# A change to a kernel

A Trainium2 kernel in raw Bass. Each change is traced through the code before it is run; then its result is given, and at the end why.

## The inputs

From the reference program:

~~~python
D_MODEL = 2048
BATCH = 1
SEQ = 128
DEPTH = 1
DEC_BATCH = 1
DEC_SEQ = 512
PAST_LEN = 128
GRID_W = 64
HEAD_DIM = 128
N_DIFF_HEADS = 8
DIFF_QK_DIM = HEAD_DIM // 2
N_GQA_HEADS = 8
N_GQA_KV_HEADS = 2
GQA_GROUP = N_GQA_HEADS // N_GQA_KV_HEADS
MIX_WIDTH = (N_DIFF_HEADS + N_GQA_HEADS) * HEAD_DIM
DIFF_QK_W = N_DIFF_HEADS * 2 * DIFF_QK_DIM
DIFF_V_W = N_DIFF_HEADS * HEAD_DIM
GQA_Q_W = N_GQA_HEADS * HEAD_DIM
GQA_KV_W = N_GQA_KV_HEADS * HEAD_DIM
IN_PROJ_W = 2 * DIFF_QK_W + DIFF_V_W + GQA_Q_W + 2 * GQA_KV_W
N_EXPERTS = 16
CAPACITY_FACTOR = 2
D_EXPERT = D_MODEL // 2
Q_BLOCK = 128
ROPE_THETA = 10000.0
NORM_EPS = 1e-6
N_MOD = 6
kernel_name = "hybrid_diff_gqa_ec_diffusion_step"
~~~

The reference program's inputs, by name, type and shape:

~~~text
x_prompt: float32 [1, 128, 2048]
x_sample: float32 [1, 512, 2048]
c: float32 [1, 2048]
cache_diff_k: float32 [1, 1, 128, 8, 2, 64]
cache_diff_v: float32 [1, 1, 128, 8, 128]
cache_gqa_k: float32 [1, 1, 128, 2, 128]
cache_gqa_v: float32 [1, 1, 128, 2, 128]
c_ctx: float32 [2048]
norm1_g: float32 [1, 2048]
norm2_g: float32 [1, 2048]
w_mod: float32 [1, 2048, 12288]
b_mod: float32 [1, 12288]
w_in: float32 [1, 2048, 4608]
w_out: float32 [1, 2048, 2048]
diff_lambda_q1: float32 [1, 64]
diff_lambda_k1: float32 [1, 64]
diff_lambda_q2: float32 [1, 64]
diff_lambda_k2: float32 [1, 64]
diff_subln_g: float32 [1, 128]
gqa_q_norm_g: float32 [1, 128]
gqa_k_norm_g: float32 [1, 128]
w_router: float32 [1, 2048, 16]
w_expert_gate: float32 [1, 16, 2048, 1024]
w_expert_up: float32 [1, 16, 2048, 1024]
w_expert_down: float32 [1, 16, 1024, 2048]
final_norm_g: float32 [2048]
~~~

## The kernel

This version passes the check below. Parts that the changes do not touch are left out, as marked.

~~~python
import math
from contextlib import ExitStack
import numpy as np
import concourse.bass as bass
from concourse import mybir
from concourse.alu_op_type import AluOpType as ALU
F32 = mybir.dt.float32
F32R = mybir.dt.float32r
BF16 = mybir.dt.bfloat16
U32 = mybir.dt.uint32
ACT = mybir.ActivationFunctionType
AX = mybir.AxisListType.X
P = 128
D = 2048
KC = D // P
LAT, CTX = 512, 128
TOK = LAT + CTX
NT = TOK // P
TL = LAT // P
PAST = 128
NB = 512
HD = 128
DH, GH, KVH = 8, 8, 2
# ... lines 24 to 27 left out
NE = 16
DE = 1024
CL, CX = 2 * LAT // NE, 2 * CTX // NE
CAP = CL + CX
EPS = 1e-6
LAM_INIT = 0.8 - 0.6 * math.exp(-0.3 * 0)
GRID_W = 64
DQ = HD // 2
SLOT = 2048
HALF = 1024
RING_A, RING_B, RING_M, RING_O = 4, 2, 2, 4
# ... lines 39 to 44 left out
XCH = 24
CXP = 32
ROW_PAD = 16
# ... lines 48 to 52 left out
PARTS = [(0, 2), (2, 4), (6, 4), (10, 4), (14, 2)]
# ... lines 54 to 87 left out
TURNED = [2, 0, 3, 1]
# ... lines 89 to 98 left out
    at, after = {}, []
# ... lines 100 to 115 left out
def make_steps():
# ... lines 117 to 120 left out
    def parts_of_rows(i, *splits):
        k0, size = PARTS[i]
# ... lines 123 to 214 left out
def build(nc, a, laid, outs):
    (x_prompt, x_sample, cvec, cache_dk, cache_dv, cache_gk, cache_gv, c_ctx, norm1_g, norm2_g, w_mod, b_mod,
     lq1, lk1, lq2, lk2, subln_g, qn_g, kn_g, w_router, final_g) = a
    y_prompt, y_sample, new_dk, new_dv, new_gk, new_gv = outs
    rope, w_mod_q, w_in_b, w_out_b, w_expert = laid
    ctx = ExitStack()
    with ctx:
        def sb(name, shape, dt=F32):
            return ctx.enter_context(nc.sbuf_tensor(name, shape, dt))
        def sem(name):
            return ctx.enter_context(nc.semaphore(name))
        acc_d = nc.dram_tensor("acc_d", [TOK, D], F32, kind="Internal").ap()
# ... lines 227 to 229 left out
        mod_d = nc.dram_tensor("mod_d", [2, 2, D], F32, kind="Internal").ap()
        H0 = 0
# ... lines 232 to 235 left out
        W0 = R0 + RING_B * SLOT
# ... lines 237 to 251 left out
        UNIT_AT = [R0 + NB, L0 + SLOT, L0 + 3 * SLOT, K0, K0 + 2 * SLOT, L0 - SLOT]
        E_AT = [u + SLOT * i for u in UNIT_AT for i in range(2)]
# ... lines 254 to 260 left out
        def at(off, *dims):
            v = arena[:, off:off + int(np.prod(dims))]
            if len(dims) == 2:
                v = v.rearrange("p (a b) -> p a b", a=dims[0])
            elif len(dims) == 3:
                v = v.rearrange("p (a b c) -> p a b c", a=dims[0], b=dims[1])
            elif len(dims) == 4:
                v = v.rearrange("p (a b c d) -> p a b c d", a=dims[0], b=dims[1], c=dims[2])
            return v
# ... lines 270 to 311 left out
        junkD = at(W0 + 4608, NB // 2).bitcast(BF16)
        wr = at(W0 + 4864, KC, NE)
        wrm = at(W0 + 5120, KC, 2, NE)
        logit = at(W0 + 5632, NT, NE)
        aff = at(W0 + 5712, NT, NE)
        tail_T = [at(W0 + 6304, NB)] + [at(W0 + 2048 + NB * i, NB) for i in range(3)] + [at(H0 + 6928, NB)]
        r_rows = at(W0 + 1280, NT, P)
        x1_cols = bass.AP(tensor=arena[:, :].tensor, offset=arena[:, Q0:END].offset,
                          ap=[[END, P], [1, (NT - 1) * D + P], [P, KC]])
        by_kind = at(W0 + 6816 + P, 3, NE)
        assert W0 + 6816 + P + 3 * NE <= E_LAST
        assert 6304 + NB <= 6816 and 2048 + 3 * NB <= 4096 and 1280 + NT * P <= 2048
        oT_hi, oT_lo = [parts_D["oT_hi"][i] for i in HI_AT], parts_D["oT_lo"]
        xs = at(H0, D + ROW_PAD)
        xsP = at(W0 + 4096, D)
        xstage = at(H0 + 2064, KC, CAP)
        xL = at(H0 + 3344, KC, CL)
        xC = at(H0 + 4368, KC, CXP)
        sg = [at(W0 + NB, NB), at(W0 + 2 * NB, NB), at(W0 + 6400, NB)]
        hid = [at(W0 + 3 * NB, DE // 4), at(W0 + 3 * NB + DE // 4, DE // 4), at(W0 + 6144, DE // 4)]
        assert W0 + 6400 + NB <= E_LAST
        FIRST = [(0, 2, 3), (2, 4, 7), (6, 6, 4), (12, 4, 5)]
        hT = [at(H0 + 6928 + DE // 4 * g, 8, 32) for g in range(3)]
# ... lines 335 to 344 stand in the diff
        sublnT = sb("sublnT", [P, 1])
        bmodT = sb("bmodT", [P, 96])
        cT = sb("cT", [P, KC, 32])
        ctmp = sb("ctmp", [P, 32])
        pick = sb("pick", [P, 64])
        modT = sb("modT", [P, 6, 2, KC])
        A1 = sb("A1", [P, 2, KC])
        A2 = sb("A2", [P, 2, KC])
        lams = sb("lams", [P, 2])
        lame = sb("lame", [P, 2])
        neglam = sb("neglam", [P, 1])
        mhalf = sb("mhalf", [P, 8])
        ssx = sb("ssx", [P, NT])
        rstd = sb("rstd", [P, NT])
        ssg = sb("ssg", [P, NT, 4])
        rg = sb("rg", [P, NT, 4])
        mx = sb("mx", [P, 2])
        nmax = sb("nmax", [P, 4, 2])
        ssum = sb("ssum", [P, 4, 2])
        rsum = sb("rsum", [P, 4, 2])
        coef = sb("coef", [P, 1])
        sso = sb("sso", [P, 2, DH])
        ro = sb("ro", [P, 2, DH])
        ss2 = sb("ss2", [P, NT, 4])
        ms2 = sb("ms2", [P, NT])
        rstd2 = sb("rstd2", [P, NT])
        rstdP = sb("rstdP", [P, NT, ROW_PAD])
        cst2 = sb("cst2", [2, 2 * NE])
        ones = at(W0 + 6816, P)[0:2]
        cstB = sb("cstB", [P, 2, NE])
        lmax = sb("lmax", [P, NT])
        affT = at(E_LAST + NB, LAT // 2)[0:4 * NE, :]
        vals = at(W0 + LAT, CL)[0:4 * NE, :]
        idx = at(W0 + LAT + CL, CL)[0:4 * NE, :].bitcast(U32)
        idxf = at(W0 + LAT + 2 * CL, CL)[0:4 * NE, :]
        slots = at(W0 + LAT + 3 * CL, 2, 2, NE)[0:CL]
        later = at(W0 + LAT + 4 * CL, NE)[0:CL, :]
        moved = at(W0 + LAT + 4 * CL + NE, NE)[0:CL, :]
        flip = at(W0 + LAT + 5 * CL, CL)[0:CL, :]
        aff32 = at(W0 + 1024, TL, 2 * NE)
        assert LAT + 6 * CL <= 1024 and 2 * NE <= CL and 4 * NE == CL
# ... lines 386 to 393 stand in the diff
            return ps[:, 512 * i:512 * (i + n)]
        c_in = sem("c_in")
        mod_landed = [sem(f"mod_landed{i}") for i in range(PLACES + RING_M)]
        w_landed = [sem(f"w_landed{i}") for i in range(RING_B)]
        out_landed = [sem(f"out_landed{i}") for i in range(RING_O)]
        mod_used = sem("mod_used")
        mod_done = sem("mod_done")
        mac_done = [sem(f"mac_done{v}") for v in range(2)]
# ... lines 402 to 418 left out
        xused = sem("xused")
# ... lines 420 to 423 left out
        x_in = [sem(f"x_in{t}") for t in range(NT)]
# ... lines 425 to 487 left out
        cols_ready = sem("cols_ready")
        acc_stored = sem("acc_stored")
        raw_stored = sem("raw_stored")
        early_stored = sem("early_stored")
        r_stored = sem("r_stored")
        fg_in = sem("fg_in")
        g2_in = sem("g2_in")
        gathered = sem("gathered")
        xs_scaled = sem("xs_scaled")
# ... lines 497 to 503 stand in the diff
        hT_ready = sem("hT_ready")
        con_out = sem("con_out")
        con_taken = sem("con_taken")
        half_taken = sem("half_taken")
        row_free = sem("row_free")
        y_taken = sem("y_taken")
        gcol_ready = sem("gcol_ready")
        rows_ready = sem("rows_ready")
        scattered = sem("scattered")
        f_squared = sem("f_squared")
        fms_ready = sem("fms_ready")
        frstd_ready = sem("frstd_ready")
        y_ready = sem("y_ready")
# ... lines 517 to 523 left out
        def slot_e(j):
            return E_AT[j % RING_E]
# ... lines 526 to 584 left out
        def unit(u):
# ... lines 586 to 588 left out
            scale = (DQ if j < DH else HD) ** -0.5
# ... lines 590 to 629 left out
        def _(sp):
            sp.dma_start(vrows[0:16, :], cvec.rearrange("o (k p) -> (o k) p", p=P)).then_inc(c_in, 16)
            sp.dma_start(vrows[16:32, :], c_ctx.rearrange("(k p) -> k p", p=P)).then_inc(c_in, 16)
            for t in range(NT):
                sp.dma_start(xrows[:, t, :], x_dram(t)).then_inc(x_in[t], 16)
# ... lines 635 to 666 left out
            for cols, src in ((slice(DH * HD, VW), gv_d), (slice(0, NB), dv_d)):
                sp.dma_start(V[:, 0:TL, cols], src[0:LAT, :].rearrange("(t p) c -> p t c", p=P)).then_inc(v_in, 16)
                sp.dma_start(V[:, NT, cols], src[LAT:TOK, :]).then_inc(v_in, 16)
# ... lines 670 to 677 left out
            for t in range(NT):
                sp.dma_start(x1[:, t, :], x_dram(t)).then_inc(x_in[t], 16)
# ... lines 680 to 686 left out
            for u in range(RING_U, XCH // 2):
                sp.wait_ge(xused, 2 * (u - RING_U) + 2)
                unit_e(0, u)
            with sp.Fori(1, NE - 1) as e:
                for u in range(XCH // 2):
                    sp.wait_ge(xused, e * XCH + (2 * (u - RING_U) + 2))
                    unit_e(e, u)
            def sums_back(t):
                sp.dma_start(finals[t], acc_d[P * t:P * (t + 1), :]).then_inc(x_in[t], 16)
            for u in range(XCH // 2):
                if u == XCH // 2 - TL:
                    sp.wait_ge(scattered, 16 * (NE - 1))
# ... lines 699 to 701 left out
                sp.wait_ge(xused, (NE - 1) * XCH + (2 * (u - RING_U) + 2))
                unit_e(NE - 1, u)
            sums_back(TL)
            for t in range(NT):
                sp.wait_ge(y_ready, t + 1)
# ... lines 707 to 710 left out
            sp.wait_ge(scattered, 16 * (NE + 1))
        @block.tensor
        def _(pe):
# ... lines 714 to 717 left out
            def four_scored(u):
                _, _, comps, _, _, _ = unit(u)
                qs, ks = slice(P * TL, P * NT), slice(LAT + PAST, LAT + PAST + CTX)
                for i, j in enumerate(four_heads(u)):
                    for c in range(comps):
                        rows = slice(0, HD) if comps == 1 else slice(DQ * c, DQ * (c + 1))
# ... lines 724 to 726 left out
            def scores(u):
# ... lines 728 to 739 left out
                for n, (c, lo, hi) in enumerate(parts):
                    if n == 5:
                        pe.wait_ge(tail_scored, TAILS[u])
                    rows = slice(0, HD) if comps == 1 else slice(DQ * c, DQ * (c + 1))
# ... lines 744 to 749 left out
            for step in STEPS:
# ... lines 751 to 756 left out
                elif kind == "cvec":
                    pe.wait_ge(c_in, 32)
                    b = xp_bank(transposes_before(step))
                    pe.transpose(b[:, 0:32], vrows[:, :], ident[0:32, 0:32]).then_inc(xp_done, 1)
                elif kind == "vectors":
                    pe.wait_ge(small_in, 16 * N_SMALL)
                    b = xp_bank(transposes_before(step))
                    pe.transpose(b[:, 0:33], grows[:, :], ident[0:33, 0:33]).then_inc(xp_done, 1)
                elif kind == "bmod":
                    b = xp_bank(transposes_before(step))
                    pe.transpose(b[:, 0:96], brows[:, :], ident[0:96, 0:96]).then_inc(xp_done, 1)
# ... lines 768 to 796 left out
                elif kind == "mod":
# ... lines 798 to 805 left out
                    if n < N_MODA and size == 4:
# ... lines 807 to 812 left out
                        mm.then_inc(mod_used if k < size - 1 else mod_done, 1)
                        continue
                    for c in range(4):
                        x, w = cT[:, 2 * k + c % 2, :], quarter_views(n)[:, 2 * (c % 2) + 1 - c // 2, :]
                        mm = pe.matmul(bank(5)[32 * c:32 * (c + 1), :], x, w, start=(k == 0), stop=(k == size - 1),
                                       skip_group_check=True)
                    mm.then_inc(mod_used if k < size - 1 else mod_done, 1)
# ... lines 820 to 937 left out
            def raw_transposes(n, t):
# ... lines 939 to 942 left out
                rows = by_pairs(x1[:, t, NB * n:NB * (n + 1)])
# ... lines 944 to 946 left out
            def router(n, pair):
                tiles = [t for t in (2 * pair, 2 * pair + 1) if t < NT]
                pe.wait_ge(rt_taken, NT * n + tiles[-1] + 1)
                for r in range(2):
                    for g in range(2 * len(tiles)):
                        t, c = tiles[g // 2], 2 * r + g % 2
                        mm = pe.matmul(bank(7)[32 * g:32 * (g + 1), P * pair:P * (pair + 1)],
                                       wrm[:, 4 * n + c].rearrange("p v e -> p (v e)"),
                                       turned_piece(n, t)[:, P * c:P * (c + 1)], start=False, stop=(n == 3 and r == 1),
                                       skip_group_check=True)
                mm.then_inc(logits_done, len(tiles))
            for i in range(32):
# ... lines 959 to 965 left out
                for t, j in turns:
# ... lines 967 to 971 left out
                    ts, cs = slice(P * t, P * (t + 1)), slice(NB * j, NB * (j + 1))
# ... lines 973 to 1024 left out
            for t in range(TL):
                half = slice(2 * NE * (t // 2), 2 * NE * (t // 2 + 1))
                mm = pe.matmul(bank(1)[half, P * (t % 2):P * (t % 2 + 1)], aff32[:, t, :], ident[:, :], start=True, stop=True,
                               skip_group_check=True)
# ... lines 1029 to 1037 left out
            for n, what in ((0, idxf), (1, vals)):
                for half, rows in ((1, high), (0, low)):
                    mm = pe.matmul(bank(3)[0:CL, NE * (2 * half + n):NE * (2 * half + n + 1)], what, rows, start=True, stop=True,
                                   skip_group_check=True)
# ... lines 1042 to 1048 left out
            pe.matmul(bank(4)[0:CL, 0:2 * NE], flip, slots[:, 1].rearrange("p n e -> p (n e)"), start=True, stop=True,
                      skip_group_check=True).then_inc(route_turned, 1)
            for _ in range(22):
                pe.matmul(bank(0)[:, 0:P], ident[:, :], ident[:, :], start=True, stop=True, skip_group_check=True)
            pe.wait_ge(cols_ready, 2)
            pe.wait_ge(cols_ready, 3)
            pe.matmul(bank(7)[0:NE, 3 * P:3 * P + CAP], off_of[:, :], ident[0:CAP, 0:CAP], start=True, stop=True,
                      skip_group_check=True).then_inc(route_turned, 1)
# ... lines 1057 to 1065 left out
            def landed(e, u):
                pe.wait_ge(xlanded[u % RING_U], e * (16 * (XCH // RING_E)) + 16 * (u // RING_U + 1))
# ... lines 1068 to 1082 left out
            def context_pair(i):
# ... lines 1084 to 1086 left out
                mm.then_inc(xused, 2)
            def down_round(b, qs, w_four, f):
                for q, g in enumerate(qs):
                    mm = pe.matmul(bank(b)[32 * q:32 * q + 32, :], hT[g][:, f, :], w_four[q], start=f == 0, stop=f == 7,
                                   skip_group_check=True)
# ... lines 1092 to 1099 left out
            def expert(e, first):
# ... lines 1101 to 1115 left out
                pe.wait_ge(y_taken, e + 1)
# ... lines 1117 to 1125 left out
                pe.wait_ge(con_taken, e + 1)
                for f in range(3):
                    context_down(f).then_inc(xused, 1)
                for f in range(3, 8):
                    if f % 2 == 0:
                        landed(e, 8 + f // 2)
                    mm = context_down(f)
                    if f == 7:
                        mm.then_inc(con_out, 1)
                    latent_down(f, 0)
                    latent_down(f, 1).then_inc(xused, 1)
# ... lines 1137 to 1144 stand in the diff
            act.activation(ctmp[:, :], vecT[:, 0:32], ACT.Exp, scale=-1.0).then_inc(silu_exp, 1)
            def take(i):
                act.wait_ge(xp_done, i + 1)
                return bank(6 + i % 2)
            def block_out(b):
                o = ORDER.index(b)
                former = [x for x in ORDER[:o] if x in ROWS_BLOCKS]
                keys = len([x for x in ORDER[:o] if x in KEY_BLOCKS])
                stored = len([x for x in ORDER[:o] if x in (8, 4)])
                for t in range(NT):
                    act.wait_ge(proj_done, NT * o + t + 1)
                    if b == 5:
                        act.activation(V[:, t if t < TL else NT, NB:2 * NB], bank(t), ACT.Copy).then_inc(proj_taken, 1)
                        continue
                    if former:
                        act.wait_ge(xp_done, transposes_before(("rows", former[-1], t)) + 1)
# ... lines 1161 to 1164 left out
                    act.activation(prow[:, t, :], bank(t), ACT.Copy).then_inc(proj_taken, 1)
# ... lines 1166 to 1171 left out
            def exps(u):
                t, j, comps, keys, _, scale = unit(u)
# ... lines 1174 to 1176 left out
                if is_four(u):
                    act.activation(four_probs(u), four_probs(u), ACT.Exp, scale=scale).then_inc(exp_done, 1)
                    return
                for c in range(comps):
                    ins = act.activation(E[:, u % 2, c, 0:keys], S_ps(u, c, keys), ACT.Exp,
                                         bias=nmax[:, u % 4, c:c + 1], scale=scale,
                                         accum_out=ssum[:, u % 4, c:c + 1])
                ins.then_inc(exp_done, 1)
            for step in STEPS:
# ... lines 1186 to 1192 left out
                elif kind == "sq":
                    t = step[1]
                    act.wait_ge(x_in[t], 16)
                    if t > 0:
                        act.wait_ge(x_squared, t)
                    act.activation(junkA, xrows[:, t, :], ACT.Square, accum_out=ssx[:, t:t + 1]).then_inc(x_squared, 1)
# ... lines 1199 to 1204 left out
                elif kind == "modcopy":
# ... lines 1206 to 1212 left out
                    act.activation(mstage[:, 0:n], bank(5)[:, 0:n], ACT.Copy).then_inc(mod_copied, 1)
                elif kind == "split":
# ... lines 1215 to 1219 left out
                    act.activation(w_hi, raw, ACT.Copy).then_inc(w_hi_ready, 1)
# ... lines 1221 to 1249 left out
                elif kind == "cache":
# ... lines 1251 to 1253 left out
                    act.activation(kT[:, h0:h0 + n, LAT:LAT + PAST], b[:, 0:n * HD].rearrange("p (h t) -> p h t", h=n),
                                   ACT.Copy).then_inc(xp_taken[i % 2], 1)
            def take_ot(i, b):
                t, r = OT_LIST[i]
                act.wait_ge(ot_done, i + 1)
                at_ = TURNED.index(r)
                dst = oT[:, 4 * at_:4 * at_ + 4, P * t:P * (t + 1)]
                src = b.rearrange("p (h t) -> p h t", h=4)
                if r < 2:
                    act.activation(dst, src, ACT.Copy, scale=sublnT[:, 0:1]).then_inc(ot_taken, 1)
                else:
                    act.activation(dst, src, ACT.Copy).then_inc(ot_taken, 1)
            def take_diff(u):
# ... lines 1267 to 1274 left out
                else:
                    act.activation(orow_of(t)[:, j, :], O_ps, ACT.Copy, scale=rsum[:, u % 4, 0:1]).then_inc(diff_taken, 1)
            def high_out(i):
# ... lines 1278 to 1282 left out
                act.activation(w_hi, raw, ACT.Copy).then_inc(wo_hi, 1)
            def high_head(e):
                act.activation(oT_hi[e][:, :], oT[:, e, :], ACT.Copy).then_inc(o_hi, 1)
# ... lines 1286 to 1314 left out
            act.dma_start(G1, mod_d[0].partition_broadcast(P)).then_inc(g1_in, 16)
# ... lines 1316 to 1324 left out
            def squares(n, tiles):
                for t in tiles:
# ... lines 1327 to 1330 left out
                    act.activation(junkD, x1[:, t, NB * n:NB * (n + 1)], ACT.Square,
                                   accum_out=ss2[:, t, n:n + 1]).then_inc(x1_squared, 1)
            def take_raw(i):
# ... lines 1334 to 1338 left out
                act.activation(turned_piece(n, t), bank(5 + i % 2), ACT.Copy).then_inc(rt_taken, 1)
            def store_rows(n):
                cols = slice(NB * n, NB * (n + 1))
                for dst in (x1_d, acc_d):
# ... lines 1343 to 1359 left out
            act.wait_ge(gathered, 16)
            for k0, n, _ in FIRST:
                cols = slice(P * k0, P * (k0 + n))
                act.activation(xsP[0:CAP, cols].rearrange("c (i r p) -> c i r p", r=2, p=P), by_pairs(xs[0:CAP, cols]), ACT.Copy,
                               scale=xs[0:CAP, D:D + 1]).then_inc(xs_scaled, 1)
            act.wait_ge(cols_ready, 2)
            act.wait_ge(route_turned, 2)
            act.dma_start(fgB, final_g.partition_broadcast(P)).then_inc(fg_in, 16)
# ... lines 1368 to 1403 stand in the diff
                return v.rearrange("o (k p) -> (o k) p", p=P)
            pool.memset(ident[:, :], 0.0).then_inc(ident_half, 1)
            pool.wait_ge(ident_half, 1)
            pool.affine_select(out=ident[:, :], in_=ident[:, :], compare_op=ALU.not_equal, fill=1.0, base=0,
                               pattern=[[-1, P]], channel_multiplier=1).then_inc(ident_ready, 1)
            pool.memset(mhalf[:, :], -0.5).then_inc(const_ready, 1)
            pool.dma_start(brows[:, :], rows16(b_mod)).then_inc(small_in, 16)
            pool.dma_start(grows[0:16, :], rows16(norm1_g)).then_inc(small_in, 16)
# ... lines 1412 to 1417 left out
            def power(out, in_, n, done):
                exponent = mhalf[:, 0:n] if isinstance(n, int) else mhalf[:, 0:n[1]].unsqueeze(1).broadcast_to([P, *n])
                pool.tensor_tensor(out, in_, exponent, ALU.pow).then_inc(done, 1)
            for t in range(NT):
                pool.wait_ge(ms_ready, t + 1)
                power(rstd[:, t:t + 1], ssx[:, t:t + 1], 1, rstd_ready)
# ... lines 1424 to 1434 left out
            pool.dma_start(gains[:, 0, :], qn_g[0].partition_broadcast(P)).then_inc(rope_in, 16)
            pool.dma_start(gains[:, 1, :], kn_g[0].partition_broadcast(P)).then_inc(rope_in, 16)
            for i, v in enumerate((lq1, lq2, lk1, lk2)):
                pool.dma_start(lamv[:, i // 2, i % 2, :], v[0].partition_broadcast(P)).then_inc(rope_in, 16)
# ... lines 1439 to 1448 left out
            for i, m in enumerate((2, 5)):
                for v in range(2):
                    pool.dma_start(mod_d[i, v:v + 1, :], b_mod[0:1, m * D:(m + 1) * D]).then_inc(bias_in, 16)
# ... lines 1452 to 1517 left out
            power(rstd2[:, :], ms2[:, :], NT, rstd2_ready)
            pool.wait_ge(rstd2_ready, 1)
            pool.tensor_copy(r_rows, rstd2[:, :].unsqueeze(2).broadcast_to([P, NT, P])).then_inc(rstd2_ready, 1)
# ... lines 1521 to 1526 left out
            pool.affine_select(out=flip, in_=flip, compare_op=ALU.not_equal, fill=1.0, base=1 - CL,
                               pattern=[[1, CL]], channel_multiplier=1).then_inc(flip_ready, 1)
# ... lines 1529 to 1532 left out
            pool.wait_ge(cols_ready, 1)
            pool.sem_inc(row_free, 1)
            pool.indirect_dma_start(xs[0:CAP, :], None, x1_d[:, :],
                                    bass.IndirectOffsetOnAxis(ap=idxC[:, 0:1], axis=0)).then_inc(gathered, 16)
            pool.wait_ge(acc_stored, N_STORED)
            pool.wait_ge(rt_taken, 4 * NT)
            pool.wait_ge(x1_squared, 4 * NT)
            for t in range(NT):
                pool.tensor_copy(x1[:, t, 3 * NB:D], tail_T[t]).then_inc(x_placed, 1)
            for e in range(NE - 1):
                pool.wait_ge(rows_ready, e + 1)
                pool.indirect_dma_start(acc_d[:, :], bass.IndirectOffsetOnAxis(ap=idxC[:, e:e + 1], axis=0),
                                        xrow_out[0:CAP, :], None, compute_op=ALU.add).then_inc(scattered, 16)
# ... lines 1546 to 1565 stand in the diff
            def link(ins):
                steps[0] += 1
                ins.then_inc(dve_step, 1)
                dve.wait_ge(dve_step, steps[0])
            def bc(v, n, axis=1):
                shape = list(v.shape)
                shape.insert(axis, n)
                return v.unsqueeze(axis).broadcast_to(shape)
# ... lines 1574 to 1578 left out
            def mean_squares(b):
                W, h = (KVH * HD, KVH) if b == 8 else (NB, NB // HD)
                for t in range(NT):
# ... lines 1582 to 1586 left out
                    ins = dve.tensor_reduce(ssg[:, t, 0:h], rz[:, 0:W].rearrange("p (h d) -> p h d", h=h), AX, ALU.add)
                    link(ins)
                dve.tensor_scalar(ssg[:, :, 0:h], ssg[:, :, 0:h], 1.0 / HD, EPS, ALU.mult, ALU.add).then_inc(rowms_ready, 1)
            def shape_rows(b, t):
# ... lines 1591 to 1596 left out
                if b >= 6:
# ... lines 1598 to 1602 left out
                    if t == TL:
                        dve.tensor_tensor(v3, v3, bc(gains[:, 1 if b == 8 else 0, :], h), ALU.mult).then_inc(roped, 1)
# ... lines 1605 to 1664 left out
            def maxima(u):
                t, j, comps, keys, _, scale = unit(u)
# ... lines 1667 to 1674 left out
                dve.tensor_scalar(nmax[:, u % 4, 0:comps], mx[:, 0:comps], -scale, None, ALU.mult).then_inc(max_done, 1)
# ... lines 1676 to 1709 left out
            for step in STEPS:
# ... lines 1711 to 1730 left out
                elif kind == "xn":
                    t = step[1]
                    dve.wait_ge(x_squared, t + 1)
                    dve.tensor_scalar(ssx[:, t:t + 1], ssx[:, t:t + 1], 1.0 / D, EPS, ALU.mult, ALU.add).then_inc(ms_ready, 1)
# ... lines 1735 to 1761 left out
                elif kind == "lam":
                    link(dve.tensor_tensor(lamv[:, 0], lamv[:, 0], lamv[:, 1], ALU.mult))
                    dve.tensor_reduce(lams[:, :], lamv[:, 0], AX, ALU.add).then_inc(lam_sum, 1)
# ... lines 1765 to 1767 left out
                elif kind == "cols":
                    mi, i = step[1], transposes_before(step)
                    m = GROUPS[mi]
                    size = PARTS[mi][1] if mi < len(PARTS) else 4
# ... lines 1772 to 1774 left out
                    if mi < len(PARTS):
                        k0 = PARTS[mi][0]
                        ks = slice(k0, k0 + size)
# ... lines 1778 to 1837 left out
            def head_squares(t, r):
# ... lines 1839 to 1844 left out
                dve.tensor_scalar(sso[:, v, hs], sso[:, v, hs], 1.0 / HD, EPS, ALU.mult, ALU.add).then_inc(oms_ready, 1)
            def head_norms(t, r):
# ... lines 1847 to 1849 left out
                dve.tensor_tensor(od, od, bc(ro[:, t // TL, hs], HD, 2), ALU.mult).then_inc(onorm_ready, 1)
# ... lines 1851 to 1882 left out
            def residual(n):
                for t in range(NT):
                    i = NT * n + t
                    if n == 0:
                        dve.wait_ge(x_in[t], 32)
# ... lines 1888 to 1912 left out
            for i in range(32):
# ... lines 1914 to 1931 left out
                if i == 1:
                    dve.wait_ge(wr_in, 16)
                    for v in range(2):
                        dve.tensor_tensor(wrm[:, :, v, :], wr[:, :, :], bc(A2[:, v, :], NE, 2), ALU.mult).then_inc(router_w, 1)
# ... lines 1936 to 1950 left out
            dve.tensor_scalar(ms2[:, :], ms2[:, :], 1.0 / D, EPS, ALU.mult, ALU.add).then_inc(ms2_ready, 1)
# ... lines 1952 to 1955 left out
            dve.tensor_copy(rstdP[:, :, :], bc(rstd2[:, :], ROW_PAD, 2)).then_inc(ms2_ready, 1)
# ... lines 1957 to 1963 left out
            dve.tensor_tensor(logit[:, :, :], logit[:, :, :], bc(lmax[:, :], NE, 2), ALU.subtract).then_inc(route_ready, 1)
# ... lines 1965 to 1982 left out
            dve.tensor_copy(slots.rearrange("p h n e -> p (h n e)"), bank(3)[0:CL, 0:4 * NE]).then_inc(route_ready, 1)
# ... lines 1984 to 1987 left out
            turned = bank(4)[0:CL, 0:2 * NE]
            dve.scalar_tensor_tensor(out=later, in0=turned[:, 0:NE], scalar=float(LAT // 2), in1=slots[:, 0, 0, :],
# ... lines 1990 to 1993 left out
            dve.tensor_copy(idxC[0:CL, 0:NE], later).then_inc(cols_ready, 1)
            dve.tensor_copy(gateC[CL:CAP, :], bank(2)[CL:CAP, NE:2 * NE])
            dve.tensor_scalar(idxC[0:CX, NE:NE + 1], bank(2)[0:CX, 3 * NE - 1:3 * NE], -float(P), None, ALU.add)
            dve.tensor_tensor(gateC[0:CL, :], turned[:, NE:2 * NE], slots[:, 0, 1, :], ALU.max).then_inc(cols_ready, 1)
            dve.wait_ge(cols_ready, 2)
            dve.wait_ge(out_done, 4 * NT)
            link(dve.tensor_copy(row_of[:, :], idxC[:, 0:NE]))
            link(dve.tensor_scalar(tile_of[:, :], row_of[:, :], float(P), None, ALU.is_ge))
            for t in range(2, NT):
                link(dve.scalar_tensor_tensor(out=tile_of[:, :], in0=row_of[:, :], scalar=float(P * t), in1=tile_of[:, :],
                                              op0=ALU.is_ge, op1=ALU.add))
            dve.scalar_tensor_tensor(out=off_of[:, :], in0=tile_of[:, :], scalar=float(D - P), in1=row_of[:, :],
                                     op0=ALU.mult, op1=ALU.add).then_inc(cols_ready, 1)
            dve.wait_ge(route_turned, 6)
            dve.tensor_copy(offs[:, :], bank(7)[0:NE, 3 * P:3 * P + CAP]).then_inc(route_ready, 1)
            lat, con = slice(0, CL), slice(CL, CAP)
            kinds = ((0, lat), (1, con))
            def scaled(k0, n, b):
                src = bank(b)[:, 0:n * CAP].rearrange("p (k c) -> p k c", k=n)
                for v, cs in kinds:
                    ins = dve.tensor_tensor(xstage[:, k0:k0 + n, cs], src[:, :, cs],
                                            bc(A2[:, v, k0:k0 + n], cs.stop - cs.start, 2), ALU.mult)
# ... lines 2016 to 2022 stand in the diff
                    for c in range(2):
                        cs = slice(DE // 4 * c, DE // 4 * (c + 1))
                        ins = dve.tensor_tensor(hid[g][64 * c:64 * (c + 1), :], bank(g)[0:64, cs], sg[g][0:64, cs], ALU.mult)
                    ins.then_inc(hid_ready, 1)
                    dve.wait_ge(hid_ready, e * 3 + (g + 1))
                    dve.transpose(hT[g].rearrange("p b i -> p (b i)"), hid[g]).then_inc(hT_ready, 1)
                dve.tensor_copy(gcol[:, :], gateC[:, bass.ds(e, 1)]).then_inc(gcol_ready, 1)
            def next_rows(e):
                dve.wait_ge(x_gathered, e + 1)
                for v, cs in kinds:
                    ins = dve.tensor_tensor(xstage[:, :, cs], xstage[:, :, cs], bc(A2[:, v, :], cs.stop - cs.start, 2), ALU.mult)
                ins.then_inc(t1_scaled, 1)
                dve.wait_ge(t1_scaled, e + 2)
                dve.wait_ge(xused, e * XCH + 16)
                shifted(slice(0, KC)).then_inc(xsT_ready, 3)
            def gather_columns(e):
                for c in range(0, CAP, 8):
                    _, places = nc.values_load_multi_w_load_instructions(
                        bass.at_runtime_partition(offs[0:1, c:c + 8], e + 1), engines=[mybir.EngineType.DVE], min_val=0,
                        max_val=(NT - 1) * D + P - 1,
                        skip_runtime_bounds_check_because="places of the top-k's indices, all below the number of tokens")
                    for i, place in enumerate(places):
                        ins = dve.tensor_copy(xstage[:, :, c + i:c + i + 1],
                                              x1_cols[:, bass.ds(place, 1), :].rearrange("p o k -> p k o"))
                ins.then_inc(x_gathered, 1)
            def expert_turn(e):
# ... lines 2049 to 2053 left out
                for n in range(2, 4):
                    ins = dve.tensor_copy(xrow_out[CL:CAP, NB * n:NB * (n + 1)], bank(6)[CXP * n:CXP * n + CX, :])
                ins.then_inc(con_taken, 1)
                dve.wait_ge(gcol_ready, e + 1)
                dve.wait_ge(con_taken, e + 2)
                for h, taken, at_least in ((0, half_taken, e + 1), (1, y_taken, e + 2)):
                    cs = slice(2 * NB * h, 2 * NB * (h + 1))
                    dve.wait_ge(taken, at_least)
                    ins = dve.scalar_tensor_tensor(out=xrow_out[0:CAP, cs], in0=xrow_out[0:CAP, cs], scalar=gcol[:, 0:1],
# ... lines 2063 to 2070 stand in the diff
                if g == len(FIRST) - 1:
                    ins.then_inc(t1_scaled, 1)
                    dve.wait_ge(t1_scaled, 1)
                else:
                    link(ins)
                ins = shifted(slice(k0, k0 + n))
                if g != 2:
                    ins.then_inc(xsT_ready, 1)
            dve.wait_ge(x_placed, NT)
            dve.wait_ge(route_turned, 2)
            for t in (TL, *range(TL)):
                x_k = x1[:, t, :].rearrange("p (k c) -> p k c", k=KC)
                r_t = bank(6)[:, P * t:P * (t + 1)] if t < TL else bank(3)[:, 2 * P:3 * P]
                dve.tensor_tensor(x_k, x_k, bc(r_t, KC), ALU.mult).then_inc(x_normed, 1)
# ... lines 2085 to 2090 stand in the diff
                dve.wait_ge(f_squared, t + 1)
                dve.tensor_scalar(ssf[:, t:t + 1], ssf[:, t:t + 1], 1.0 / D, EPS, ALU.mult, ALU.add).then_inc(fms_ready, 1)
            def final_scale(t, cols=slice(0, D)):
# ... lines 2094 to 2099 stand in the diff
            for t in range(TL):
# ... lines 2101 to 2132 stand in the diff
    cols = []
    for dim in (DQ, HD):
        sec = dim // 2
        inv = (10000.0 ** (-np.arange(0, sec, 2, dtype=np.float32) / sec)).astype(np.float32)
        ang = np.stack([row[:, None] * inv, col[:, None] * inv], axis=1)
        sign = np.array([-1.0, 1.0], np.float32)[None, None, :, None]
        both = np.stack([ang, ang], axis=2)
        cols += [np.cos(both).reshape(LAT, dim), (np.sin(both) * sign).reshape(LAT, dim)]
    return np.concatenate(cols, axis=1).astype(np.float32)
def by_quarters(w):
    v = np.asarray(w)[0, :, 0:2 * D].reshape(KC, P, 2, KC, P)
    chunks = []
    for k0, size in PARTS:
        rows = 8 // size
        part = v[:, :, :, k0:k0 + size].reshape(KC // rows, rows, P, 2, P * size)
        chunks.append(part.transpose(0, 2, 1, 3, 4).reshape(KC // rows, P, 4, NB))
    return np.ascontiguousarray(np.concatenate(chunks))
def by_blocks(w):
    rows, cols = np.asarray(w).shape[1:]
    v = np.asarray(w)[0].reshape(rows // (4 * P), 4, P, cols // NB, NB)
    return np.ascontiguousarray(v.transpose(3, 0, 2, 1, 4)).reshape(rows // (4 * P) * (cols // NB), P, 4, NB)
def by_units(gate, up, down):
    first = [np.asarray(w)[0].reshape(NE, KC // 2, P, 1, 2 * DE) for w in (gate, up)]
    last = np.asarray(down)[0].reshape(NE, DE // P // 2, 2, P, D).transpose(0, 1, 3, 2, 4)
    return np.ascontiguousarray(np.concatenate([np.concatenate(first, axis=3), last], axis=1)).reshape(NE, -1, P, 2 * D)
# ... lines 2158 to 2163 left out
def kernel(**inputs):
# ... lines 2165 to 2180 left out
    outs = [nc.dram_tensor(f"out_{i}", s, F32, kind="ExternalOutput").ap() for i, s in enumerate(_OUTS)]
# ... lines 2182 to 2184 left out
~~~

## The check

Each version is built for the chip and then run in the instruction-level simulator with its race detector on. The run must end, and the outputs must be finite and agree with the reference within bounds. A version can fail by a data race, a semaphore race, a deadlock, NaN or inf, wrong values, a read of memory that it has not written, or a refusal by the build. The simulator fills memory that was never written with NaN and refuses most reads of bytes that still belong to an earlier tile.

## Change 1, to the kernel above

~~~diff
--- before.py
+++ after.py
@@ -335,10 +335,17 @@
         row_of, tile_of, off_of = [at(H0 + 7696 + NE * i, NE)[0:CAP, :] for i in range(3)]
         offs = at(H0 + 7744, CAP)[0:NE, :].bitcast(U32)
         xrow_out = at(H0 + 4880, D)
+        HB = D // 2
+        sum_lat, sum_con = at(H0, HB), at(H0 + HB, NB)
+        end_lat, end_con = at(H0 + 4880, HB), at(H0 + 4880 + HB, NB)
+        g2_lat, g2_con = at(W0 + 4096, HB), at(W0 + 4096 + HB, NB)
+        pair_lat, pair_con, pick_lat, pick_con = [at(W0 + 5632 + P * i, P) for i in range(4)]
+        fg_lat, fg_con = at(W0 + 2048, HB), at(W0 + 2048 + HB, NB)
         assert 4880 + D <= 6928 and L0 - SLOT == H0 + 8192
         G2 = at(W0 + 2048, D)
         fgB = at(E_LAST, D)
         junkF = at(E_AT[1], D)
+        last_tile = at(E_AT[2], D)
         finals = [x1[:, t, :] for t in range(NT)]
         ident = sb("ident", [P, P])
         vecT = sb("vecT", [P, 65])
@@ -386,8 +393,11 @@
         gateC = sb("gateC", [CAP, NE])
         idxC = sb("idxC", [CAP, NE + 1], U32)
         gcol = sb("gcol", [CAP, 1])
+        idx_end = sb("idx_end", [P, 3], U32)
+        gate_end = sb("gate_end", [P, 2])
+        row_gate = sb("row_gate", [CAP, 2])
         ssf = sb("ssf", [P, NT])
-        ssr, rrow = ms2[0:CAP, 0:2], ms2[0:CAP, 2:3]
+        ssr, r_end = ms2[:, 0:3], ms2[:, 3:5]
         rf = sb("rf", [P, NT])
         ps = ctx.enter_context(nc.psum_tensor("ps", [P, 8 * 512], F32))
         def bank(i, n=1):
@@ -497,7 +507,9 @@
         t1_done = sem("t1_done")
         t1_scaled = sem("t1_scaled")
         xsT_ready = sem("xsT_ready")
-        xC_zero = sem("xC_zero")
+        g2_spread = sem("g2_spread")
+        tile_weighted = sem("tile_weighted")
+        sums_paired = sem("sums_paired")
         lat_done = sem("lat_done")
         sig_done = sem("sig_done")
         hid_ready = sem("hid_ready")
@@ -1137,8 +1149,17 @@
             pe.wait_ge(route_ready, 5)
             gathered_transposes((0, 1))
             expert(0, True)
+            pe.wait_ge(cols_ready, 4)
+            for i, picked in enumerate((pick_lat, pick_con)):
+                pe.matmul(bank(7)[:, 2 + 2 * i:4 + 2 * i], picked[0:CAP, :], row_gate[:, :], start=True, stop=True,
+                          skip_group_check=True)
             with pe.Fori(1, NE) as e:
                 expert(e, False)
+            pe.wait_ge(f_squared, NT + 2)
+            pe.matmul(bank(7)[:, 0:1], pair_lat, ssr[:, 0:1], start=True, stop=False, skip_group_check=True)
+            pe.matmul(bank(7)[:, 0:1], pair_lat, ssr[:, 1:2], start=False, stop=True, skip_group_check=True).then_inc(sums_paired, 1)
+            pe.wait_ge(f_squared, NT + 3)
+            pe.matmul(bank(3)[:, 0:1], pair_con, ssr[:, 2:3], start=True, stop=True, skip_group_check=True).then_inc(sums_paired, 1)
         @block.scalar
         def _(act):
             was_taken(act, 0)
@@ -1368,36 +1389,56 @@
             act.wait_ge(g2_stored, 64)
             act.wait_ge(x_placed, NT)
             act.dma_start(G2[0:CL, :], mod_d[1, 0].partition_broadcast(CL)).then_inc(g2_in, 16)
-            act.dma_start(G2[CL:CAP, :], mod_d[1, 1].partition_broadcast(CX)).then_inc(g2_in, 16)
+            act.dma_start(G2[CL:CL + CXP, :], mod_d[1, 1].partition_broadcast(CXP)).then_inc(g2_in, 16)
             act.sem_inc(y_taken, 1)
             def final_squares(t):
                 act.wait_ge(x_in[t], 48)
                 if t > 0:
                     act.wait_ge(f_squared, t)
                 act.activation(junkF, finals[t], ACT.Square, accum_out=ssf[:, t:t + 1]).then_inc(f_squared, 1)
-            for e in range(NE):
+            def hidden(e):
                 for g in range(3):
                     if g < 2:
                         act.wait_ge(lat_done, 2 * e + g + 1)
                     else:
                         act.wait_ge(xused, e * XCH + 16)
                     act.activation(sg[g][0:64, :], bank(g)[64:128, :], ACT.Silu).then_inc(sig_done, 1)
+            for e in range(NE - 1):
+                hidden(e)
                 if e > 0:
                     act.wait_ge(scattered, 16 * e)
-                if e == NE - 1:
-                    for t in range(NT):
-                        final_squares(t)
                 act.wait_ge(con_out, e + 1)
                 for n in range(2):
                     act.activation(xrow_out[CL:CAP, NB * n:NB * (n + 1)], bank(6)[CXP * n:CXP * n + CX, :], ACT.Copy)
                 act.wait_ge(xused, e * XCH + 24)
                 act.activation(xrow_out[0:CL, 0:2 * NB], bank(4, 2)[0:CL, :], ACT.Copy).then_inc(half_taken, 1)
                 act.activation(xrow_out[0:CL, 2 * NB:4 * NB], bank(4, 2)[CL:2 * CL, :], ACT.Copy).then_inc(y_taken, 1)
+            lat, con = slice(0, CL), slice(CL, CL + CXP)
             for h in range(2):
-                act.wait_ge(rows_ready, NE + h)
-                act.wait_ge(f_squared, NT + h)
-                act.activation(junkF[0:CAP, 0:2 * NB], xrow_out[0:CAP, 2 * NB * h:2 * NB * (h + 1)], ACT.Square,
-                               accum_out=ssr[:, h:h + 1]).then_inc(f_squared, 1)
+                act.activation(g2_lat[CL * h:CL * (h + 1), :], G2[lat, HB * h:HB * (h + 1)], ACT.Copy)
+            for n in range(4):
+                ins = act.activation(g2_con[CXP * n:CXP * (n + 1), :], G2[con, NB * n:NB * (n + 1)], ACT.Copy)
+            ins.then_inc(g2_spread, 1)
+            act.wait_ge(g2_spread, 1)
+            act.wait_ge(rows_ready, NE - 1)
+            act.wait_ge(fg_in, 16)
+            for h in range(2):
+                act.activation(fg_lat[CL * h:CL * (h + 1), :], fgB[CL * h:CL * (h + 1), HB * h:HB * (h + 1)], ACT.Copy)
+            for n in range(4):
+                ins = act.activation(fg_con[CXP * n:CXP * (n + 1), :], fgB[CXP * n:CXP * (n + 1), NB * n:NB * (n + 1)], ACT.Copy)
+            ins.then_inc(g2_spread, 1)
+            hidden(NE - 1)
+            act.wait_ge(scattered, 16 * (NE - 1))
+            for t in range(NT):
+                final_squares(t)
+            act.wait_ge(f_squared, NT)
+            act.wait_ge(tile_weighted, 1)
+            act.wait_ge(frstd_ready, NT)
+            act.activation(finals[TL], last_tile, ACT.Copy, scale=rf[:, TL:TL + 1]).then_inc(y_ready, 1)
+            for i, rows in enumerate((end_lat[:, 0:NB], end_lat[:, NB:HB], end_con)):
+                act.wait_ge(rows_ready, NE + i)
+                act.wait_ge(f_squared, NT + i)
+                act.activation(junkF[:, 0:NB], rows, ACT.Square, accum_out=ssr[:, i:i + 1]).then_inc(f_squared, 1)
         @block.gpsimd
         def _(pool):
             def rows16(v):
@@ -1546,20 +1587,25 @@
                 pool.wait_ge(scattered, 16 * (e + 1))
                 pool.sem_inc(row_free, 1)
             pool.wait_ge(xs_scaled, len(FIRST))
-            pool.indirect_dma_start(xs[0:CAP, 0:D], None, acc_d[:, :],
-                                    bass.IndirectOffsetOnAxis(ap=idxC[:, NE - 1:NE], axis=0)).then_inc(gathered, 16)
+            pool.wait_ge(cols_ready, 5)
+            pool.indirect_dma_start(sum_lat, None, acc_d.rearrange("t (h d) -> (t h) d", h=2),
+                                    bass.IndirectOffsetOnAxis(ap=idx_end[:, 0:1], axis=0)).then_inc(gathered, 16)
+            pool.indirect_dma_start(sum_con, None, acc_d.rearrange("t (n d) -> (t n) d", n=4),
+                                    bass.IndirectOffsetOnAxis(ap=idx_end[:, 1:2], axis=0)).then_inc(gathered, 16)
             for t in range(NT):
                 pool.wait_ge(fms_ready, t + 1)
                 power(rf[:, t:t + 1], ssf[:, t:t + 1], 1, frstd_ready)
-            pool.wait_ge(fms_ready, NT + 1)
-            pool.tensor_tensor(rrow, ssr[:, 0:1], mhalf[0:CAP, 0:1], ALU.pow).then_inc(frstd_ready, 1)
-            pool.wait_ge(rows_ready, NE + 2)
+            for i in range(2):
+                pool.wait_ge(fms_ready, NT + 1 + i)
+                power(r_end[:, i:i + 1], r_end[:, i:i + 1], 1, frstd_ready)
+            pool.wait_ge(rows_ready, NE + 3)
             pool.wait_ge(y_out, 16 * TL)
-            pool.indirect_dma_start(y_sample[0], bass.IndirectOffsetOnAxis(ap=idxC[0:CL, NE - 1:NE], axis=0),
-                                    xrow_out[0:CL, :], None).then_inc(scattered, 16)
+            pool.indirect_dma_start(y_sample[0].rearrange("t (h d) -> (t h) d", h=2),
+                                    bass.IndirectOffsetOnAxis(ap=idx_end[:, 0:1], axis=0), end_lat, None).then_inc(scattered, 16)
+            pool.wait_ge(rows_ready, NE + 4)
             pool.wait_ge(c_out, 16)
-            pool.indirect_dma_start(y_prompt[0], bass.IndirectOffsetOnAxis(ap=idxC[0:CX, NE:NE + 1], axis=0),
-                                    xrow_out[CL:CAP, :], None).then_inc(scattered, 16)
+            pool.indirect_dma_start(y_prompt[0].rearrange("t (n d) -> (t n) d", n=4),
+                                    bass.IndirectOffsetOnAxis(ap=idx_end[:, 2:3], axis=0), end_con, None).then_inc(scattered, 16)
         @block.vector
         def _(dve):
             steps = [0]
@@ -2016,7 +2062,10 @@
                 return ins
             def shifted(ks):
                 dve.tensor_tensor(xL[:, ks, :], xstage[:, ks, lat], bc(modT[:, 3, 0, ks], CL, 2), ALU.add)
-                return dve.tensor_tensor(xC[:, ks, 0:CX], xstage[:, ks, con], bc(modT[:, 3, 1, ks], CX, 2), ALU.add)
+                n = ks.stop - ks.start
+                twice = xstage[:, ks, con].unsqueeze(2).broadcast_to([P, n, CXP // CX, CX])
+                shift = modT[:, 3, 1, ks].unsqueeze(2).unsqueeze(3).broadcast_to([P, n, CXP // CX, CX])
+                return dve.tensor_tensor(xC[:, ks, :].rearrange("p k (r c) -> p k r c", c=CX), twice, shift, ALU.add)
             def expert_hidden(e):
                 for g in range(3):
                     dve.wait_ge(sig_done, e * 3 + (g + 1))
@@ -2063,8 +2112,6 @@
                                                    in1=G2[0:CAP, cs], op0=ALU.mult, op1=ALU.mult)
                 ins.then_inc(rows_ready, 1)
             dve.sem_inc(con_taken, 1)
-            dve.memset(xC[:, :, :], 0.0).then_inc(xC_zero, 1)
-            dve.wait_ge(xC_zero, 1)
             for g, (k0, n, b) in enumerate(FIRST):
                 dve.wait_ge(t1_done, g + 1)
                 ins = scaled(k0, n, b)
@@ -2085,6 +2132,17 @@
             dve.wait_ge(g2_in, 32)
             dve.wait_ge(x_normed, NT)
             dve.wait_ge(route_ready, 5)
+            dve.tensor_copy(row_gate[:, 0:1], idxC[:, NE - 1:NE])
+            dve.tensor_copy(row_gate[:, 1:2], gateC[:, NE - 1:NE])
+            for picked, rows, size in ((pick_lat, lat, CL), (pick_con, con, CX)):
+                same = ident[0:CAP, rows].unsqueeze(1).broadcast_to([CAP, P // size, size])
+                dve.tensor_copy(picked[0:CAP, :].rearrange("p (g q) -> p g q", q=size), same)
+            for pair, size in ((pair_lat, CL), (pair_con, CXP)):
+                same = ident[:, :].rearrange("p (g q) -> p q g", q=size)
+                link(dve.tensor_reduce(pair[:, 0:size], same, AX, ALU.add))
+                for at_ in range(size, P, size):
+                    ins = dve.tensor_copy(pair[:, at_:at_ + size], pair[:, 0:size])
+            ins.then_inc(cols_ready, 1)
             with dve.Fori(0, NE - 1) as e:
                 expert_turn(e)
             def final_mean(t):
@@ -2094,6 +2152,15 @@
                 dve.wait_ge(frstd_ready, t + 1)
                 return dve.scalar_tensor_tensor(out=finals[t][:, cols], in0=finals[t][:, cols], scalar=rf[:, t:t + 1],
                                                 in1=fgB[:, cols], op0=ALU.mult, op1=ALU.mult)
+            for h in range(2):
+                dve.tensor_scalar(idx_end[CL * h:CL * (h + 1), 0:1], bank(7)[CL * h:CL * (h + 1), 2:3], 2.0, float(h),
+                                  ALU.mult, ALU.add)
+            for n in range(4):
+                rows = slice(CXP * n, CXP * (n + 1))
+                dve.tensor_scalar(idx_end[rows, 1:2], bank(7)[rows, 4:5], 4.0, float(n), ALU.mult, ALU.add)
+                dve.tensor_scalar(idx_end[rows, 2:3], bank(7)[rows, 4:5], 4.0, float(n - 4 * LAT), ALU.mult, ALU.add)
+            gates = bank(7)[:, 2:6].rearrange("p (i c) -> p i c", c=2)[:, :, 1]
+            dve.tensor_copy(gate_end[:, :], gates).then_inc(cols_ready, 1)
             expert_hidden(NE - 1)
             dve.wait_ge(fg_in, 16)
             final_mean(0)
@@ -2101,32 +2168,36 @@
                 if t + 1 < TL:
                     final_mean(t + 1)
                 final_scale(t).then_inc(y_ready, 1)
+            dve.wait_ge(x_in[TL], 48)
+            dve.tensor_tensor(last_tile, finals[TL], fgB, ALU.mult).then_inc(tile_weighted, 1)
+            final_mean(TL)
             dve.wait_ge(row_free, NE)
+            dve.wait_ge(gathered, 48)
+            dve.wait_ge(g2_spread, 1)
+            dve.wait_ge(xused, NE * XCH)
+            for q in range(2):
+                cs = slice(NB * q, NB * (q + 1))
+                ins = dve.scalar_tensor_tensor(out=end_lat[:, cs], in0=bank(4 + q), scalar=gate_end[:, 0:1], in1=g2_lat[:, cs],
+                                               op0=ALU.mult, op1=ALU.mult)
+            link(ins)
+            for q in range(2):
+                cs = slice(NB * q, NB * (q + 1))
+                dve.tensor_tensor(end_lat[:, cs], end_lat[:, cs], sum_lat[:, cs], ALU.add).then_inc(rows_ready, 1)
             dve.wait_ge(con_out, NE)
-            for n in range(2, 4):
-                ins = dve.tensor_copy(xrow_out[CL:CAP, NB * n:NB * (n + 1)], bank(6)[CXP * n:CXP * n + CX, :])
-            ins.then_inc(con_taken, 1)
-            final_mean(TL)
-            final_scale(TL, slice(0, D // 2))
-            dve.wait_ge(gcol_ready, NE)
-            dve.wait_ge(con_taken, NE + 1)
-            dve.wait_ge(gathered, 32)
-            for h, taken, at_least in ((0, half_taken, NE), (1, y_taken, NE + 1)):
-                cs = slice(2 * NB * h, 2 * NB * (h + 1))
-                dve.wait_ge(taken, at_least)
-                link(dve.scalar_tensor_tensor(out=xrow_out[0:CAP, cs], in0=xrow_out[0:CAP, cs], scalar=gcol[:, 0:1],
-                                              in1=G2[0:CAP, cs], op0=ALU.mult, op1=ALU.mult))
-                dve.tensor_tensor(xrow_out[0:CAP, cs], xrow_out[0:CAP, cs], xs[0:CAP, cs], ALU.add).then_inc(rows_ready, 1)
-            final_scale(TL, slice(D // 2, D)).then_inc(y_ready, 1)
-            dve.wait_ge(f_squared, NT + 2)
-            link(dve.tensor_tensor(ssr[:, 0:1], ssr[:, 0:1], ssr[:, 1:2], ALU.add))
-            dve.tensor_scalar(ssr[:, 0:1], ssr[:, 0:1], 1.0 / D, EPS, ALU.mult, ALU.add).then_inc(fms_ready, 1)
-            dve.wait_ge(frstd_ready, NT + 1)
-            for h in range(2):
-                cs = slice(2 * NB * h, 2 * NB * (h + 1))
-                ins = dve.scalar_tensor_tensor(out=xrow_out[0:CAP, cs], in0=xrow_out[0:CAP, cs], scalar=rrow,
-                                               in1=fgB[0:CAP, cs], op0=ALU.mult, op1=ALU.mult)
-            ins.then_inc(rows_ready, 1)
+            link(dve.scalar_tensor_tensor(out=end_con, in0=bank(6), scalar=gate_end[:, 1:2], in1=g2_con,
+                                          op0=ALU.mult, op1=ALU.mult))
+            dve.tensor_tensor(end_con, end_con, sum_con, ALU.add).then_inc(rows_ready, 1)
+            def end_mean(i):
+                dve.wait_ge(sums_paired, i + 1)
+                dve.tensor_scalar(r_end[:, i:i + 1], bank((7, 3)[i])[:, 0:1], 1.0 / D, EPS, ALU.mult, ALU.add).then_inc(fms_ready, 1)
+            end_mean(0)
+            dve.wait_ge(g2_spread, 2)
+            for i, (rows, weights) in enumerate(((end_lat, fg_lat), (end_con, fg_con))):
+                dve.wait_ge(frstd_ready, NT + 1 + i)
+                dve.scalar_tensor_tensor(out=rows, in0=rows, scalar=r_end[:, i:i + 1], in1=weights, op0=ALU.mult, op1=ALU.mult)\
+                    .then_inc(rows_ready, 1)
+                if i == 0:
+                    end_mean(1)
 def rope_tables():
     t = np.arange(LAT)
     row, col = (t // GRID_W).astype(np.float32), (t % GRID_W).astype(np.float32)
~~~

### Trace

1. Hunks in order.
- Views: `sum_*` at H0, `end_*` over `xrow_out`, `g2_*` at W0+4096, `pair_*`/`pick_*` at W0+5632..6144, `fg_*` over `G2`, `last_tile` at E_AT[2].
- New `idx_end`, `gate_end`, `row_gate`; `ssr`, `r_end` in `ms2`.
- `xC_zero` goes; `g2_spread`, `tile_weighted`, `sums_paired` come.
- PE: pick matmuls into bank 7 columns 2:6, pair matmuls into banks 7 and 3.
- ACT: G2 load on 32 partitions, spread copies, last expert split out, tile 4 scaled on ACT, three squares.
- Pool: two gathers, two powers, two scatters through `idx_end`.
- DVE: `shifted` duplicates columns, `xC` memset removed, constants built, indices read from bank 7, new tail.

2. `cols_ready`. Values 1 to 3 come from routing; the last `pair_con` copy gives 4, the `gate_end` copy 5. PE waits 4 before reading `row_gate` and `pick_*`, Pool waits 5 before `idx_end`. Both increments sit on the last DVE instruction of their run, so the waits cover the writers. `link` after each `tensor_reduce` orders `pair[:, 0:size]` before its copies.

3. Old users of W0+5632..6144. `logit` and `aff` (5632..5792) were consumed in routing, before `route_ready` 5. `xsP` spans W0+4096..6144, read by PE's first transposes; DVE waits `t1_done` 1..4 in the FIRST loop before writing `pair_*`, which ends those reads. `hid[2]` begins at 6144, just outside.

4. Is bank 7 columns 2:6 ready when DVE reads it after its loop? PE issues the picks after `expert(0, True)`. DVE's trip e=14 runs `next_rows` with `xused >= 14*24+16 = 352`, an increment from expert 14's matmuls. The Trainium skill, "PSUM — Partial Sum Buffer", states that matmuls start and complete in program order, so the picks are complete. DVE's earlier `offs` read of bank 7 precedes `cols_ready` 4. The printed expert lines use banks 0..2, 4, 5 and 6; the banks of `gathered_transposes` and `context_pair` are left out. The second `start=True` clears bits only, so columns 2:4 keep their data.

5. Index values. `pick_lat[c, g*64+q] = ident[c, q]`, so partition m holds slot m%64; index 2·row+h matches bank 4/5 partitions 64h.. holding half h, as the old copies `bank(4, 2)[CL:2 * CL, :]` show. `pick_con` gives partition m slot 64+m%16; quadrant n gets 4·row+n, and 4·row+n−2048 for `y_prompt`: row 512, n=0 gives 0; row 639, n=3 gives 511. In range. Partitions 16..31 of each quadrant repeat 0..15, fed by the duplicated `xC` columns (2×16 = CXP); `shifted` over all FIRST ranges (0,2),(2,4),(6,6),(12,4) writes all 16 chunks, so the memset is not missed.

6. G2 spread on ACT. The copies read `G2`, loaded under `g2_in`; ACT's loop waited `scattered` 224, which follows `rows_ready` 14, which follows DVE's `g2_in` 32. They write W0+4096..5632; H0+4096 is a different base, and `xsP` is dead by step 3. Start partitions are 0, 32, 64, 96. `fg_lat` and `fg_con` overwrite G2's first 1536 columns only after `g2_spread` 1 (ACT's own reads) and `rows_ready` 15 (DVE's last G2 read, trip 14). `fg_in` 16 covers `fgB`.

7. Gathers. `sum_lat`, `sum_con` cover H0..H0+1536 inside `xs`, guarded by `xs_scaled` 4 and `scattered` 240. `gathered` runs 16, 32, 48; the only new wait is 48, the full count. The old value-16 wait on ACT is passed long before, since `xs_scaled` follows it.

8. `end_*` over `xrow_out`. `row_free` reaches 1+15 = 16 = NE after the fifteenth scatter lands, and DVE waits for that. ACT no longer copies into `xrow_out` for expert 15. Banks 4, 5 are read after `xused >= 384`, the last `latent_down`; bank 6 after `con_out` 16. ACT touches only banks 0..2 in `hidden(15)`. The removed waits on `gcol_ready`, `con_taken` 17, `half_taken` 16, `y_taken` 17 guarded data no longer used. PE's expert 15 needs `y_taken` 16 (1+15) and `con_taken` 16 (1+15), both reached.

9. `last_tile` at E_AT[2], a weight slot. DVE writes it after `x_in[4] >= 48`. SP issues `sums_back(TL)` after the trip u=11 wait `xused >= 360 + 2*(11-6)+2 = 372` if RING_U is 6, as six UNIT_AT entries indicate. Expert 15's chunk j uses slot j%12: slot 2 holds chunks 2 and 14. Chunk 14 is unit 7, loaded after `xused >= 364`, and read by PE until `xused` reaches 376. Does a wait of 372 leave chunk 14 live? The `x_in[4]` wait alone does. But DVE runs `expert_hidden(15)` earlier, which waits `sig_done` 48; that Silu follows ACT's `xused >= 15*24+16 = 376`. Chunks 0..15 are then used. The next fills: down units 8..11 are chunks 16..23, slots 4..11. Slots 0..3 get no further load, so `last_tile` is free, provided increments follow chunk use; those lines are left out.

10. Tile 4. DVE writes `last_tile = finals[4]*fgB`, signals `tile_weighted`, then `final_mean(4)` waits `f_squared` 5. ACT's square of tile 4 needs only `x_in[4]` 48 and `f_squared` 4. ACT then waits `f_squared` 5, `tile_weighted` 1, `frstd_ready` 5 before overwriting `finals[4]`. `y_ready`: DVE's four increments come in program order before `tile_weighted`, so ACT's is always the fifth and SP's waits 1..5 each have one meaning.

11. Tail counts. `rows_ready`: 15 from the loop, 16 and 17 from the latent adds, 18 from `end_con`, 19 and 20 from the final scales. ACT waits 16, 17, 18 with `f_squared` 5, 6, 7 guarding `junkF`. PE waits `f_squared` 7 for `ssr[:, 0:2]`, 8 for `ssr[:, 2:3]`. Pool waits 19 and 20. `fms_ready` 6, 7 and `frstd_ready` 6, 7 pair up; `end_mean(1)` comes after frstd 6 and needs only `sums_paired` 2, reachable from `rows_ready` 18. No cycle forms. Final `scattered` is 240+32 = 272 = 16·17.

12. PSUM in the tail. PE's write to bank 7 column 0 follows `f_squared` 7, hence `rows_ready` 17, hence DVE's index reads of bank 7. DVE reads bank 7 after `sums_paired` 1 while PE writes bank 3, a separate bank. The final scale of `end_lat` overwrites data ACT squared; `frstd_ready` 6 descends from `f_squared` 7, and 7 from 8 for `end_con`. `pair_lat[k,m]` is 1 for k≡m mod 64 and `pair_con` mod 32, so each sum spans 2048 columns. Every DVE operation has at most one PSUM input, all starting at equal partitions.

13. Remaining exposure. The `y_prompt` scatter names each destination twice. The Trainium skill, "DMA: Bandwidth & Descriptors", warns that with repeated indices one writer's data lands. Both copies come from identical columns, gate, gathered sums and rstd, so either writer gives the same row; that the matmuls feeding `hid[2]` carry all 32 columns is not printed. Whether the builder refuses repeats, or fp32 matmuls one column wide, the Trainium skill does not say.

14. Weighing. No printed line gives a certain fault. The riskiest new access is DVE's write of `last_tile` into a weight slot, closed by ACT's `act.wait_ge(xused, e * XCH + 16)` passed on through `sig_done`. The repeated scatter indices and the unsignalled picks rank next. The forecast is a pass, with a race the likeliest alternative.

Verdict before the run: it passes the check (chance of passing: 62 in 100).

### Result

The version passed the check. It also gave the right result on a Trainium2 chip.

## Why change 1 passed

A near version failed with a data race:

~~~text
PsumBankConflict: PSUM bank conflict (core 0): PE WRITE(ps) and the earlier DVE READ(ps) both use PSUM bank 7, partitions 0-31, and nothing orders them: the earlier instruction is DVE instruction #2673 and engine PE is only synchronized with DVE instructions through #2672.
Prior Instruction I-12687 : DVE TensorScalarPtr wait:S[sums_paired]>=1 out=[dt.float32@ms2_set+3:[[5, 128], [1, 1]]] in=[dt.float32@ps_set+3584:[[4096, 128], [1, 1]], 0.00048828125, 0.000001] op0=AluOpType.mult reverse0=False op1=AluOpType.add reverse1=False apply_transpose=False is_tensor_scalar_addr=False is_scalar_tensor_tensor=False is_tensor_tensor_scan=False negate_second_output=False  update:S[fms_ready]++1
[cut]
~~~

From that version to this one:

~~~diff
--- before.py
+++ after.py
@@ -1160,5 +1160,5 @@
             pe.matmul(bank(7)[:, 0:1], pair_lat, ssr[:, 1:2], start=False, stop=True, skip_group_check=True).then_inc(sums_paired, 1)
             pe.wait_ge(f_squared, NT + 3)
-            pe.matmul(bank(7)[:, 1:2], pair_con, ssr[:, 2:3], start=True, stop=True, skip_group_check=True).then_inc(sums_paired, 1)
+            pe.matmul(bank(3)[:, 0:1], pair_con, ssr[:, 2:3], start=True, stop=True, skip_group_check=True).then_inc(sums_paired, 1)
         @block.scalar
         def _(act):
@@ -2190,5 +2190,5 @@
             def end_mean(i):
                 dve.wait_ge(sums_paired, i + 1)
-                dve.tensor_scalar(r_end[:, i:i + 1], bank(7)[:, i:i + 1], 1.0 / D, EPS, ALU.mult, ALU.add).then_inc(fms_ready, 1)
+                dve.tensor_scalar(r_end[:, i:i + 1], bank((7, 3)[i])[:, 0:1], 1.0 / D, EPS, ALU.mult, ALU.add).then_inc(fms_ready, 1)
             end_mean(0)
             dve.wait_ge(g2_spread, 2)
~~~

The easiest place to break is the PSUM tail. DVE's `end_mean(0)` reads `bank(7)[:, 0:1]` after `sums_paired` 1. PE's context matmul waits only `pe.wait_ge(f_squared, NT + 3)`, value 8. That descends from `rows_ready` 18, incremented by the DVE add on `end_con`, the instruction just before `end_mean(0)`. So PE is ordered after that add and not after the read.

The near version wrote `bank(7)[:, 1:2]` there. Its message names the read: `wait:S[sums_paired]>=1`, `out=ms2_set+3` (`r_end[:, 0:1]`), `in=ps_set+3584` (7·512, bank 7 column 0), DVE #2673, with PE synchronized through #2672 only. The PE write is given as bank 7, which is the `pair_con` matmul, the only PE instruction after the wait for `f_squared` 8 and the one PE line that differs. The columns differ, 0 against 1, but the deciding rule, from the message and from the Trainium skill, "PSUM — Partial Sum Buffer", is that two engines may not use one bank and quadrant unordered, whatever the addresses; that page reports wrong reads and error 1004 on trn2.

This version keeps it right with `pe.matmul(bank(3)[:, 0:1], pair_con, ...)` and `bank((7, 3)[i])[:, 0:1]`. Bank 3's last printed reader, `r_t` under `x_normed`, precedes `rows_ready` 18 on DVE, and `end_mean(1)` waits `sums_paired` 2.

The trace in hindsight. Step 12 decided it: DVE reads bank 7 "while PE writes bank 3, a separate bank", the line the near version lacked. Step 9 took RING_U = 6 from the six `UNIT_AT` entries and took on trust that increments follow chunk use in left-out lines; step 4 rested on unprinted banks of `gathered_transposes` and `context_pair`, step 13 on the unprinted matmuls over the context columns. The pass settles that the simulator accepts these repeated scatter indices, whose rows are identical, that the build accepts the one-column fp32 matmuls, and that the detector finds `last_tile` and the unsignalled picks ordered. The chip run gave right values with the repeated indices.

To carry over. When a change adds small matmuls whose results DVE reads from PSUM while PE may already issue the next one, trace which DVE instruction PE's wait really descends from. If the read lies after it, the next write needs another bank or quadrant, or a wait that covers the read; a different column of the same bank and quadrant does not separate them.
